# A change to a kernel

A Trainium2 kernel in Tile. Each change is traced through the code before it is run; then its result is given, and at the end why.

## The inputs

From the reference program:

~~~python
D_MODEL = 2048
BATCH = 1
SEQ = 256
DEPTH = 1
DEC_BATCH = 8
DEC_SEQ = 4
PAST_LEN = 2048
PAGE_SIZE = 128
MIX_WIDTH = D_MODEL
GLA_WIDTH = MIX_WIDTH // 2
HGRN_WIDTH = MIX_WIDTH - GLA_WIDTH
GLA_HEADS = 4
GLA_DK = GLA_WIDTH // 2 // GLA_HEADS
GLA_DV = GLA_WIDTH // GLA_HEADS
GLA_RANK = 16
GLA_TAU = 16.0
HGRN_EXPAND = 128
HGRN_HEADS = HGRN_WIDTH // HGRN_EXPAND
HGRN_DI = HGRN_WIDTH // HGRN_HEADS
D_FF = ((8 * D_MODEL // 3 + 255) // 256) * 256
CHUNK = 64
EPS = 1e-6
IN_SIZES = (GLA_HEADS * GLA_DK,
            GLA_HEADS * GLA_DK,
            GLA_WIDTH,
            GLA_RANK,
            GLA_WIDTH,
            HGRN_HEADS * HGRN_EXPAND,
            HGRN_HEADS * HGRN_EXPAND,
            HGRN_WIDTH,
            HGRN_WIDTH)
IN_WIDTH = sum(IN_SIZES)
kernel_name = "hymba_gla_hgrn2_macaron_step"
_drawn_inputs = setup_inputs
def setup_inputs(seed: int = 0) -> dict:
    key = jax.random.key(seed)
    ks = jax.random.split(key, 16)
    f32 = jnp.float32
    def nrm(k, shape, scale):
        return jax.random.normal(k, shape, f32) * scale
    return {
        "x_prompt": nrm(ks[0], (BATCH, SEQ, D_MODEL), 1.0),
        "x_sample": nrm(ks[1], (DEC_BATCH, DEC_SEQ, D_MODEL), 1.0),
        "state_gla": nrm(ks[2], (DEPTH, DEC_BATCH, GLA_HEADS, GLA_DK, GLA_DV), 1.0),
        "state_hgrn": nrm(ks[3], (DEPTH, DEC_BATCH, HGRN_HEADS, HGRN_EXPAND, HGRN_DI), 1.0),
        "norm_gains": 1.0 + nrm(ks[4], (DEPTH, 6, D_MODEL), 0.02),
        "ffn1_w_in": nrm(ks[5], (DEPTH, D_MODEL, 2 * D_FF), D_MODEL ** -0.5),
        "ffn1_w_out": nrm(ks[6], (DEPTH, D_FF, D_MODEL), D_FF ** -0.5),
        "ffn2_w_in": nrm(ks[7], (DEPTH, D_MODEL, 2 * D_FF), D_MODEL ** -0.5),
        "ffn2_w_out": nrm(ks[8], (DEPTH, D_FF, D_MODEL), D_FF ** -0.5),
        "mix_w_in": nrm(ks[9], (DEPTH, D_MODEL, IN_WIDTH), D_MODEL ** -0.5),
        "gla_w_gate_up": nrm(ks[10], (DEPTH, GLA_RANK, GLA_HEADS * GLA_DK), GLA_RANK ** -0.5),
        "gla_b_gate": nrm(ks[11], (DEPTH, GLA_HEADS * GLA_DK), 0.01),
        "gla_norm": 1.0 + nrm(ks[12], (DEPTH, GLA_DV), 0.02),
        "hgrn_gamma": nrm(ks[13], (DEPTH, HGRN_HEADS * HGRN_EXPAND), 0.1),
        "hgrn_norm": 1.0 + nrm(ks[14], (DEPTH, HGRN_DI), 0.02),
        "mix_w_out": nrm(ks[15], (DEPTH, MIX_WIDTH, D_MODEL), MIX_WIDTH ** -0.5),
    }
def setup_inputs(seed=0):
    import zlib
    import numpy as np
    out = dict(_drawn_inputs(seed))
    spreads = {}
    factors = {'gla_b_gate': 8.0, 'gla_norm': 5.893, 'hgrn_norm': 5.808}
    for name, (base, spread) in spreads.items():
        noise = np.random.default_rng([zlib.crc32(name.encode()), seed]).standard_normal(out[name].shape)
        drawn = base * np.exp(spread * noise) if base else spread * noise
        out[name] = __import__('jax').numpy.asarray(drawn.astype(out[name].dtype))
    for name, factor in factors.items():
        out[name] = (out[name] * factor).astype(out[name].dtype)
    return out
~~~

## The kernel

This version passes the check below. Parts that the changes do not touch are left out, as marked.

~~~python
import math
from contextlib import ExitStack
import concourse.bass as bass
import concourse.tile as tile
from concourse import mybir
from concourse.masks import make_identity
from concourse._compat import with_exitstack
F32 = mybir.dt.float32
F32R = mybir.dt.float32r
U8 = mybir.dt.uint8
AF = mybir.ActivationFunctionType
ALU = mybir.AluOpType
PSUM = bass.MemoryType.PSUM
P = 128
TP = 256
TS = 32
T = TP + TS
NB = 8
ST = 4
D = 2048
KT = D // P
DFF = 5632
CH = 512
NCH = DFF // CH
EPS = 1e-6
LEVELS = 8
QSCALE = 128.0 ** -0.5
RAW_BUFS = 3
HL_BUFS = 4
SCAN_LAG = 4
X_EARLY = 12
class Weights:
    def __init__(self, tc, rawp, hlp):
        self.tc, self.nc, self.rawp, self.hlp = tc, tc.nc, rawp, hlp
        self.srcs, self.raws, self.parts = [], {}, {}
        self.loaded = self.split = self.used = 0
        self.extra, self.extra_units = None, ()
        self.behind = None
    def begin_extra(self, pool, units):
        self.extra, self.extra_units = pool, units
    def add(self, src):
        self.srcs.append(src)
    def load(self):
        i, src = self.loaded, self.srcs[self.loaded]
        raw = self.rawp.tile([P, 1024], F32, name=f"raw{i}", tag="raw")
        if isinstance(src, list):
            for c, part in src:
                w = part.shape[2]
                self.nc.sync.dma_start(raw.rearrange("p (a b) -> p a b", b=512)[:, :, c:c + w], part)
        else:
            self.nc.sync.dma_start(raw.rearrange("p (a b) -> p a b", b=src.shape[2]), src)
        self.raws[i] = raw
        self.loaded += 1
    def fill(self):
        while self.loaded < min(len(self.srcs), self.split + RAW_BUFS):
            self.load()
    def part(self):
        for _ in self.pieces(1):
            pass
    def pieces(self, n):
        i = self.split
        raw = self.raws.pop(i)
        pool = self.extra if i in self.extra_units else self.hlp
        h = pool.tile([P, 1024], F32R, name=f"wh{i}", tag="wh")
        l = pool.tile([P, 1024], F32R, name=f"wl{i}", tag="wl")
        self.parts[i] = (h, l)
        self.split += 1
        for c in range(0, 1024, 1024 // n):
            c = slice(c, c + 1024 // n)
            i1 = self.nc.scalar.activation(h[:, c], raw[:, c], AF.Copy).ins
            i2 = self.nc.vector.tensor_tensor(l[:, c], raw[:, c], h[:, c].bitcast(F32), op=ALU.subtract).ins
            yield i1, i2
    def room(self):
        more = self.split in self.extra_units
        held = sum((i in self.extra_units) == more for i in range(self.used, self.split))
        return held < (2 if more else HL_BUFS)
    def ahead(self, most=99):
        if self.behind is not None:
            ins, self.behind = self.behind, None
            with self.tc.issue_after(ins):
                self.ahead(most)
            return
        self.fill()
        while self.split < len(self.srcs) and self.room() and most:
            self.part()
            self.fill()
            most -= 1
    def next(self):
        if self.used >= self.split:
            self.ahead()
        p = self.parts.pop(self.used)
        self.used += 1
        return p
@with_exitstack
def trunk_kernel(ctx, tc, x_prompt, x_sample, state_gla, state_hgrn, norm_gains, f1_in, f1_out, f2_in, f2_out,
# ... lines 96 to 98 left out
    V, S, G, PE = nc.vector, nc.scalar, nc.gpsimd, nc.tensor
    const = ctx.enter_context(tc.tile_pool(name="const", bufs=1))
    xpool = ctx.enter_context(tc.tile_pool(name="xpool", bufs=1))
    rawp = ctx.enter_context(tc.tile_pool(name="rawp", bufs=RAW_BUFS))
    hlp = ctx.enter_context(tc.tile_pool(name="hlp", bufs=HL_BUFS))
    mmp = ctx.enter_context(tc.tile_pool(name="mmp", bufs=5, space=PSUM))
    aux = ctx.enter_context(tc.tile_pool(name="aux", bufs=3, space=PSUM))
    sqp = ctx.enter_context(tc.tile_pool(name="sqp", bufs=2))
    colp = ctx.enter_context(tc.tile_pool(name="colp", bufs=2))
    tables = {AF.Exp: "natural_log_exp_and_others", AF.Ln: "natural_log_exp_and_others",
              AF.Sqrt: "sqrt_and_others", AF.Silu: "silu_and_others"}
    cur = {"set": None, "load": None, "users": []}
    def order(ins, before):
        tc.add_manual_dep(ins, before.name, mybir.DependencyInfo(mybir.DependencyClass.NoSync,
                                                                 mybir.DependencyReason.DATA), reason="act table")
    def act_set(func):
        if cur["set"] != tables[func]:
            ins = S.preload_act_table_set(tables[func]).ins
            for u in cur["users"]:
                order(ins, u)
            cur.update(set=tables[func], load=ins, users=[])
    def act(out, in_, func, **kw):
        act_set(func)
        ins = S.activation(out, in_, func, **kw).ins
        order(ins, cur["load"])
        cur["users"].append(ins)
        return ins
    def mmtile(name):
        return mmp.tile([P, 512], F32, name=name, tag="mm")
    def auxtile(name):
        return aux.tile([P, 512], F32, name=name, tag="aux")
    W = Weights(tc, rawp, hlp)
    def block_units(w, col, k0, nk, width=512):
        per = 1024 // width
        for k in range(k0, k0 + nk, per):
            W.add(w[k * P:(k + per) * P, col:col + width].rearrange("(k p) c -> p k c", p=P))
    def pair_units(w, col0, col1, nk):
        for k in range(0, nk, 2):
            W.add([(256 * i, w[k * P:(k + 2) * P, c:c + 256].rearrange("(k p) c -> p k c", p=P))
                   for i, c in enumerate((col0, col1))])
    def ffn_ops():
        ops = [("in", 0, 1)]
        for c in range(1, NCH - 1):
            ops += [("in", c, 1), ("out", c - 1, 1)]
        return ops + [("in", NCH - 1, 1), ("out", NCH - 2, 2)]
    def ffn_units(w_in, w_out):
        for kind, c, n in ffn_ops():
            if kind == "in":
                block_units(w_in, c * CH, 0, KT)
                block_units(w_in, DFF + c * CH, 0, KT)
            else:
                for o in range(4):
                    block_units(w_out, o * 512, 4 * c, 4 * n)
    HORDER = [("hfq", 0), ("hi", 0), ("hfq", 1), ("hi", 1), ("hfq", 2), ("hfq", 3)]
    def wider(n):
        return {i for i in range(n - 44, n + 4) if i // 2 % 3 == (n + 2) // 2 % 3}
    ffn_units(f1_in[0], f1_out[0])
    mixer_start = len(W.srcs)
    mi = mix_in[0]
    for g in range(2):
# ... lines 159 to 167 left out
    for o in range(4):
        block_units(mix_out[0], o * 512, 0, KT)
    ffn2_start = len(W.srcs)
    ffn_units(f2_in[0], f2_out[0])
    ident = const.tile([P, P], F32, name="ident")
    make_identity(nc, ident)
    onesD = const.tile([P, P], F32, name="onesD")
    G.memset(onesD, 1.0 / D)
    epst = const.tile([P, 1], F32, name="epst")
    G.memset(epst, EPS)
    gate = const.tile([P, 3], F32, name="gate")
    prm = const.tile([P, 111], F32, name="prm")
    hg1 = const.tile([P, 2 * KT], F32, name="hg1")
    lb = const.tile([P, 8], F32, name="lb")
    omlb = const.tile([P, 8], F32, name="omlb")
    AHEAD = 4
    UPDATED = 8
    EARLY = 4
    x = [xpool.tile([P, T], F32, name=f"x{k}") for k in range(KT)]
    y = [xpool.tile([P, T], F32, name=f"y{k}") for k in range(KT)]
    xh = [xpool.tile([P, T], F32R, name=f"xh{k}") for k in range(KT)]
    xl = [xpool.tile([P, T], F32R, name=f"xl{k}") for k in range(KT)]
    rt = xpool.tile([P, T], F32, name="rt")
    rp = xpool.tile([P, T], F32, name="rp")
    acc = xpool.tile([P, T], F32, name="acc")
    def gain(i, k):
        return prm[:, i * KT + k:i * KT + k + 1]
    def split_to(parts, src, col):
        i1 = S.activation(parts[0], src, AF.Copy, scale=col).ins
        i2 = V.scalar_tensor_tensor(parts[1], src, col, parts[0].bitcast(F32), op0=ALU.mult, op1=ALU.subtract).ins
        return i1, i2
    def split_x(gi, k):
        return split_to((xh[k], xl[k]), x[k], gain(gi, k))
    first = ExitStack()
    ldp = first.enter_context(tc.tile_pool(name="ld", bufs=4, side="right"))
    stage = ldp.tile([96, P], F32, name="stage", bufs=1)
    stage2 = ldp.tile([P, P], F32, name="stage2", bufs=1)
    G.memset(stage2, 0.0)
    S.dma_start(stage, norm_gains.rearrange("o g (k p) -> (o g k) p", p=P))
    G.dma_start(stage2[0:4, :], gla_b.rearrange("o (k p) -> (o k) p", p=P))
    G.dma_start(stage2[4:12, :], hgrn_gamma.rearrange("o (k p) -> (o k) p", p=P))
    G.dma_start(stage2[12:14, :], gla_norm.rearrange("o (k p) -> (o k) p", p=P))
    G.dma_start(stage2[14:15, :], hgrn_norm)
    xins = []
    for s in range(4):
        xin = ldp.tile([P, 3, 512], F32, name=f"xin{s}", tag="xin")
        V.memset(xin[:, 2, :], 0.0)
        nc.sync.dma_start(xin[:, 0:2, :], x_prompt[0, :, s * 512:(s + 1) * 512].rearrange("(t p) c -> p t c", p=P))
        nc.sync.dma_start(xin[0:TS, 2, :], x_sample[:, :, s * 512:(s + 1) * 512].rearrange("b t c -> (b t) c"))
        xins.append(xin)
        if s < RAW_BUFS:
            W.load()
    tp = auxtile("tp_prm")
    PE.transpose(tp[:, 0:96], stage, ident[0:96, 0:96])
    V.tensor_copy(prm[:, 0:96], tp[:, 0:96])
    def x_tile(k):
        s, c = k // 4, slice(k % 4 * P, (k % 4 + 1) * P)
        tp = auxtile(f"tp_x{k}")
        for t in range(2):
            PE.transpose(tp[:, t * P:(t + 1) * P], xins[s][:, t, c], ident)
        PE.transpose(tp[:, TP:TP + P], xins[s][:, 2, c], ident)
        if k % 2:
            S.activation(x[k], tp[:, 0:T], AF.Copy)
        else:
            V.tensor_copy(x[k], tp[:, 0:T])
        return split_x(0, k)
    pin = ()
    for k in range(AHEAD):
        if k % 2 == 0:
            unit = W.pieces(2)
        for part in (lambda: x_tile(k), lambda: next(unit)):
            with ExitStack() as es:
                for i in pin:
                    es.enter_context(tc.issue_after(i))
                pin = part()
        if k % 2 == 1:
            W.fill()
    def prm2():
        tp = auxtile("tp_prm2")
        PE.transpose(tp[:, 0:P], stage2, ident)
        V.tensor_copy(prm[:, 96:111], tp[:, 0:15])
    V.tensor_scalar(hg1[:, 0:KT], prm[:, 16:32], 0.5, None, op0=ALU.mult)
    V.tensor_scalar(hg1[:, KT:], prm[:, 80:96], 0.5, None, op0=ALU.mult)
    def lower_bounds():
        gam = prm[:, 100:108]
        V.tensor_tensor(lb, gam, gam, op=ALU.max)
        V.tensor_tensor(lb, gam, lb, op=ALU.subtract)
        act(lb, lb, AF.Exp)
        V.reciprocal(omlb, lb)
        V.tensor_tensor(omlb, lb, omlb, op=ALU.mult)
        V.tensor_tensor(lb, omlb, omlb, op=ALU.subtract)
        V.tensor_scalar(omlb, lb, -1.0, 1.0, op0=ALU.mult, op1=ALU.add)
    def sq_add(src, k, pool=0, late=KT, n=KT):
        sq = acc if k == 0 else sqp.tile([P, T], F32, name="sq", tag="sq")
        if k < late:
            ins = S.activation(sq, src, AF.Square).ins
        else:
            ins = V.tensor_tensor(sq, src, src, op=ALU.mult).ins
        if 0 < k < n:
            (G if k < pool else V).tensor_tensor(acc, acc, sq, op=ALU.add)
        return sq, ins
    def mean_cols(ms, parts, c0, c1, start):
        for i, part in enumerate(parts):
            for t, toks in enumerate(part):
                ins = PE.matmul(ms[:, c0 + t:c0 + t + 1], toks, onesD[:, 0:1], start=start and i + t == 0,
                                stop=i == len(parts) - 1, skip_group_check=True).ins
        rc = colp.tile([P, c1 - c0], F32, name="rc", tag="rc")
        act(rc, ms[:, c0:c1], AF.Sqrt, bias=epst)
        V.reciprocal(rc, rc)
        return rc, ins
    def spread(rc, name):
        ps = auxtile(name)
        for t in range(3):
            eye = ident if t < 2 else ident[:, P - TS:P]
            PE.matmul(ps[:, t * P:min(t * P + P, T)], rc[:, t:t + 1].broadcast_to([P, P]), eye, start=t == 0,
                      stop=True, skip_group_check=True)
        return ps
    def rstd(dst, parts, name):
        ms = auxtile(name)
        for i, part in enumerate(parts):
            PE.matmul(ms[:, 0:T], onesD, part, start=i == 0, stop=i == len(parts) - 1)
        act(dst, ms[:, 0:T], AF.Sqrt, bias=epst)
        return V.reciprocal(dst, dst).ins
    class PreNorm:
        def __init__(self, name, update, ahead):
            self.name, self.update, self.ahead, self.late = name, update, ahead, []
        def tick0(self, k):
            if k + self.ahead < KT:
                self.split = self.update(k + self.ahead)
        def tick1(self, k):
            if k < 8:
                with tc.issue_after(self.split[0]), tc.issue_after(self.split[1]):
                    for j in (2 * k, 2 * k + 1):
                        sq_add(x[j], j)
            if k == 9:
                ins = rstd(rt, (acc,), self.name)
                behind = [G.memset(gate[:, 0:1], 0.0).ins, V.tensor_copy(gate[:, 1:2], epst).ins,
                          S.activation(gate[:, 2:3], epst, AF.Copy).ins]
                with ExitStack() as es:
                    for i in behind:
                        order(i, ins)
                        es.enter_context(tc.issue_after(i))
                    for f in self.late:
                        f()
    class Fill:
        def __init__(self, pool, name, gains, gnext):
            self.gnext, self.name = gnext, name
            self.gains = pool.tile([P, EARLY], F32, name=f"{name}g")
            V.tensor_tensor(self.gains, gains[:, 0:EARLY], prm[:, gnext * KT:gnext * KT + EARLY], op=ALU.mult)
            self.tiles = [[[pool.tile([P, T], F32R, name=f"{name}{n}{p}{k}") for p in "hl"] for k in range(EARLY)]
                          for n in "xy"]
        def old(self):
            for k in range(EARLY):
                split_to(self.tiles[0][k], x[k], gain(self.gnext, k))
        def new(self, k):
            if k < EARLY:
                split_to(self.tiles[1][k], y[k], self.gains[:, k:k + 1])
        def products(self, mm, ps):
            self.ps = auxtile(self.name)
            n = 0
            for dst, parts in ((ps, self.tiles[0]), (self.ps[:, 0:T], self.tiles[1])):
                for k in range(EARLY):
                    for ready in mm(dst, k, parts[k], dst is not ps and k == EARLY - 1):
                        with ExitStack() as es:
                            if n >= 2:
                                es.enter_context(tc.issue_after(self.mean))
                            ready()
                        n += 1
                        if n == 8:
                            self.go()
        def scaled(self):
            self.sum = sqp.tile([P, T], F32, name="fsum", tag="pn")
            S.activation(self.sum, self.ps[:, 0:T], AF.Copy)
            V.tensor_tensor(self.sum, self.sum, self.scale[:, 0:T], op=ALU.mult)
        def total(self, ps):
            V.tensor_tensor(self.sum, self.sum, ps, op=ALU.add)
            return self.sum
    def post_norm(gcol, gnext, lasts, name, fill):
        parts = [[sq[:, c:c + P] for c in (0, P, T - P)] for sq in (acc, *(sq for sq, _ in lasts))]
        rc, fill.mean = mean_cols(auxtile(name), parts, 0, 3, True)
        with tc.issue_after(lasts[-1][1]):
            W.ahead(1)
        def update(k):
            V.tensor_tensor(y[k], y[k], fill.scale[:, 0:T], op=ALU.mult)
            ins = V.scalar_tensor_tensor(x[k], y[k], gcol(k), x[k], op0=ALU.mult, op1=ALU.add).ins
            return *split_x(gnext, k), ins
        def go():
            fill.scale = spread(rc, name + "s")
            for k in range(UPDATED):
                with ExitStack() as es:
                    if k == 1:
                        es.enter_context(tc.issue_after(ins[2]))
                    ins = update(k)
                if k == AHEAD:
                    W.behind = ins[0]
        fill.go = go
        return update
    def block(name, nk, rhs, evac, width=512, tick=None, tail=1, hold=False, most=99, fill=None):
        nf, per = width // P, 1024 // width
        nu = nk // per
        ps = [mmtile(f"{name}_{f}") for f in range(nf)]
        ws = [W.next() for _ in range(EARLY // per)] if fill else []
        def mm3(dst, w, f, k, parts, start, stop):
            c = (k % per) * width + f * P
            yield lambda: PE.matmul(dst, w[0][:, c:c + P], parts[0], start=start, stop=False)
            yield lambda: PE.matmul(dst, w[0][:, c:c + P], parts[1], start=False, stop=False)
            yield lambda: PE.matmul(dst, w[1][:, c:c + P], parts[0], start=False, stop=stop)
        def mm(w, f, k):
            if not fill or f or k >= EARLY:
                for ready in mm3(ps[f][:, 0:T], w, f, k, rhs(k), k == 0, k == nk - 1):
                    ready()
        if fill:
            fill.products(lambda dst, k, parts, stop: mm3(dst, ws[k // per], 0, k, parts, k == 0, stop), ps[0][:, 0:T])
        for u in range(nu - tail):
            w = ws.pop(0) if ws else W.next()
            for k in range(u * per, (u + 1) * per):
                for f in range(nf):
                    mm(w, f, k)
                if tick is not None:
                    tick(k)
            W.ahead(most)
            if fill and u == 5:
                fill.scaled()
        ws = [W.next() for _ in range(tail)]
        for f in range(nf):
            for k in range((nu - tail) * per, nk):
                mm(ws[k // per - (nu - tail)], f, k)
            evac(f, fill.total(ps[f][:, 0:T]) if fill and f == 0 else ps[f][:, 0:T])
        for k in range((nu - tail) * per, nk):
            if tick is not None:
                tick(k)
        if not hold:
            W.ahead()
    def xrhs(k):
        return xh[k], xl[k]
    def ffn(tag, gcol, gnext, pn, before, fill=None):
        final = gnext is None
        border = []
        with ExitStack() as pools:
            fp = pools.enter_context(tc.tile_pool(name=f"ffn{tag}", bufs=2))
            hid, final_tiles = {}, []
            def do_in(c):
                hh = fp.tile([P, 4, T], F32R, name=f"hh{tag}_{c}", tag="hh")
                hl = fp.tile([P, 4, T], F32R, name=f"hl{tag}_{c}", tag="hl")
                hid[c] = (hh, hl)
                gs = []
                def gate(g):
                    def run():
                        V.tensor_tensor(g, g, rt, op=ALU.mult)
                        act(g, g, AF.Silu)
                    return run
                def ev_gate(f, ps):
                    g = fp.tile([P, T], F32, name="g", tag="g", bufs=6)
                    gs.append(g)
                    if c == 0:
                        V.tensor_copy(g, ps)
                        pn.late.append(gate(g))
                    else:
                        V.tensor_tensor(g, ps, rt, op=ALU.mult)
                        act(g, g, AF.Silu)
                def ev_up(f, ps):
                    u = fp.tile([P, T], F32, name="u", tag="u", bufs=3)
                    V.tensor_tensor(u, ps, rt, op=ALU.mult)
                    V.tensor_tensor(u, u, gs[f], op=ALU.mult)
                    S.activation(hh[:, f, :], u, AF.Copy)
                    V.tensor_tensor(hl[:, f, :], u, hh[:, f, :].bitcast(F32), op=ALU.subtract)
                if c == 0:
                    block(f"gate{tag}_0", KT, xrhs, ev_gate, tick=pn.tick0, most=1 if final else 99, fill=fill)
                    before.close()
                    if not final:
                        border.append(Border(mixer_start, hg1, gnext))
                else:
                    block(f"gate{tag}_{c}", KT, xrhs, ev_gate)
                if final and c == 0:
                    last_pool()
                block(f"up{tag}_{c}", KT, xrhs, ev_up, tick=pn.tick1 if c == 0 else None)
            lasts, zs = [], []
            def last_pool():
                zp = pools.enter_context(tc.tile_pool(name="last", bufs=1, side="right", reuse_waits="tile"))
                for n in ("z", "x"):
                    final_tiles.append((zp.tile([P, 2, D], F32, name=f"{n}T"), zp.tile([P, D // 4], F32, name=f"{n}S"),
                                        zp.tile([P, 4, P], F32, name=f"{n}g")))
            def by_token(src, k, dst, _, group):
                tp = auxtile("tp_f")
                for t in range(2):
                    PE.transpose(tp[:, t * P:(t + 1) * P], src[:, t * P:(t + 1) * P], ident)
                S.activation(dst[:, :, k * P:(k + 1) * P], tp[:, 0:TP].rearrange("p (t c) -> p t c", c=P), AF.Copy)
            def samples(j, _, dst, group):
                tp = auxtile("tp_s")
                PE.transpose(tp[:, 0:P], group[:, j, :], ident)
                S.activation(dst[:, j * P:(j + 1) * P], tp[:, 0:P], AF.Copy)
            def do_out(c, n):
                hs = [hid.pop(c + i) for i in range(n)]
                if final:
                    zt, xt = final_tiles
                end = c + n == NCH
                if end:
                    act_set(AF.Sqrt)
                    if not final:
                        border[0].fill.old()
                for o in range(4):
                    def ev(f, ps):
                        k = 4 * o + f
                        if c == 0:
                            S.activation(y[k], ps, AF.Copy)
                        else:
                            V.tensor_tensor(y[k], ps, y[k], op=ALU.add)
                        if end:
                            m = KT - 1 if final else KT - 2
                            sq = sq_add(y[k], k, 0, m - 1, m)
                            if k >= m:
                                lasts.append(sq)
                            if not final:
                                border[0].fill.new(k)
                            else:
                                if k > 1:
                                    by_token(zs.pop(0), k - 2, *zt)
                                z = fp.tile([P, TP], F32, name="z", tag="u", bufs=3)
                                S.activation(z, y[k][:, 0:TP], AF.Copy, scale=gcol(k))
                                S.activation(zt[2][:, f, o * TS:(o + 1) * TS], y[k][:, TP:T], AF.Copy, scale=gcol(k))
                                zs.append(z)
                                if o == 3 and f:
                                    samples(f - 1, *zt)
                    block(f"out{tag}_{c}_{o}", 4 * n, lambda k: [t[:, k % 4, :] for t in hs[k // 4]], ev,
                          tail=2 if end and o == 3 else 1, hold=end and o == 3)
                    k = 4 * (c - 4) + o
                    if final and 0 <= k < KT:
                        G.tensor_copy(xt[2][:, k % 4, k // 4 * TS:(k // 4 + 1) * TS], x[k][:, TP:T])
                        if k >= KT - 4:
# ... lines 497 to 499 left out
            for kind, c, n in ffn_ops():
                do_out(c, n) if kind == "out" else do_in(c)
            if final:
                zt, xt = final_tiles
                def rest(s):
                    if s < 0:
                        by_token(zs.pop(0), KT - 2, *zt)
                        by_token(zs.pop(0), KT - 1, *zt)
                        samples(3, *zt)
                    elif 4 * s >= X_EARLY:
                        for k in range(4 * s, 4 * s + 4):
                            by_token(x[k], k, *xt)
# ... lines 512 to 514 left out
    def finish(last, rest, zt, xt):
        (zT, zS, _), (xT, xS, _) = zt, xt
        ms = auxtile("postf")
        rc, _ = mean_cols(ms, [[sq[:, t * P:(t + 1) * P] for t in range(2)] for sq in (acc, last)], 0, 2, True)
        four = []
        for sq in (acc, last):
            r = sqp.tile([P, 4, TS], F32, name="sq4", tag="pn")
# ... lines 522 to 524 left out
        rcs, _ = mean_cols(ms, four, 2, 3, False)
        def add(z, x, t):
            V.scalar_tensor_tensor(z, z, rc[:, t:t + 1] if t < 2 else rcs, x, op0=ALU.mult, op1=ALU.add)
# ... lines 528 to 538 left out
    def mixer(pn, border):
        with ExitStack() as mx:
            gp = mx.enter_context(tc.tile_pool(name="gp", bufs=2))
            cst = mx.enter_context(tc.tile_pool(name="cst", bufs=1))
            tmp = mx.enter_context(tc.tile_pool(name="tmp", bufs=2))
            sp = []
            def scan_pool():
                border.pools.close()
                sp.append(mx.enter_context(tc.tile_pool(name="scan", bufs=2, side="right", reuse_waits="tile")))
                for i in range(2):
                    its2.append(sp[0].tile([P, 256], F32, name=f"it{i}", bufs=1))
                    vs32.append(sp[0].tile([P, 512], F32, name=f"vs{i}", bufs=1))
                    qm.append(sp[0].tile([P, 9 * 64], F32R, name=f"qm{i}", bufs=1))
            ones = {dv: cst.tile([P, P], F32R, name=f"ones{dv}") for dv in (256, 128)}
            mk = cst.tile([P, 576], U8, name="mk")
            bmask = cst.tile([96, NB], F32, name="bmask")
            sel = cst.tile([P, TS], F32, name="sel")
            its2, vs32, qm = [], [], []
            aw, alr = y[KT - 2:], y[KT - 3]
            ahl = gp.tile([P, 32 * KT + 96], F32R, name="ahl", tag="V")
            Dg = cst.tile([P, 2, 2, P], F32, name="Dg")
            Ds = cst.tile([P, 2, TS], F32, name="Ds")
            Dflat = Dg.rearrange("p i a c -> p (i a) c")
            def setup():
                mi32 = sp[0].tile([P, 576], mybir.dt.int32, name="mi32", tag="E", bufs=3)
                bm32 = tmp.tile([96, NB], mybir.dt.int32, name="bm32", tag="qs")
                araw = tmp.tile([P, KT, 16], F32, name="araw", tag="ls")
# ... lines 566 to 588 left out
            pn.late.append(setup)
            def halves(t, h, right):
                v = t[:, :, 0:T if h <= 2 else TP].rearrange("p a (n two k) -> p a n two k", two=2, k=h)
                return v[:, :, :, 1 if right else 0, :]
            def group_tiles(nm):
                return {n: gp.tile([P, 2, T], F32, name=f"{n}_{nm}", tag=n) for n in ("q", "k", "pre")}
            def by_token(tp, src, src3):
                for t in range(2):
                    PE.transpose(tp[:, t * P:(t + 1) * P], src[:, t * P:(t + 1) * P], ident)
                PE.transpose(tp[0:96, TP:TP + P], src3, ident)
            def stack(dst, tp, low):
                S.activation(dst, tp[0:96, TP:TP + P], AF.Copy)
                r = slice(low, low + TS)
                V.tensor_tensor(dst[r, :], tp[r, TP:TP + P], dst[r, :].bitcast(F32), op=ALU.subtract)
            def vtiles(nm):
                vs32.append(vs32.pop(0))
                return (gp.tile([P, 2, 512], F32, name=f"V{nm}", tag="V"), vs32[-1],
                        gp.tile([96, 512], F32R, name=f"Vs{nm}", tag="Vs"))
            def ev_v(Vt, V32, Vs):
                def ev(f, ps):
                    vt = tmp.tile([P, TP + 96], F32, name="vt", tag="vt")
                    V.tensor_tensor(vt[:, 0:TP], ps[:, 0:TP], rt[:, 0:TP], op=ALU.mult)
                    V.tensor_tensor(vt[:, TP:].rearrange("p (n t) -> p n t", n=3),
                                    ps[:, TP:T].unsqueeze(1).broadcast_to([P, 3, TS]),
                                    rt[:, TP:T].unsqueeze(1).broadcast_to([P, 3, TS]), op=ALU.mult)
                    tp = auxtile("tp_v")
                    by_token(tp, vt, vt[:, TP:])
                    c = slice(f * P, (f + 1) * P)
                    S.activation(Vt[:, 0:2, c], tp[:, 0:TP].rearrange("p (t c) -> p t c", c=P), AF.Copy)
                    S.activation(V32[0:TS, c], tp[0:TS, TP:TP + P], AF.Copy)
                    stack(Vs[:, c], tp, TS)
                return ev
            def log_sigmoid(out, z):
                e = tmp.tile([P, T], F32, name="ls", tag="ls")
                S.activation(e, z, AF.Abs)
                act(e, e, AF.Exp, scale=-1.0)
                act(e, e, AF.Ln, bias=1.0)
                V.scalar_tensor_tensor(out, z, 0.0, e, op0=ALU.min, op1=ALU.subtract)
            def scan(d, Vt, V32, Vs, gla, ytile0, s0, sp_out, ss_out):
# ... lines 628 to 632 left out
                suf = sp[0].tile([P, 2, T], F32, name="suf", tag="suf", bufs=1)
                X = rp[:, 0:2 * P].rearrange("p (a c) -> p a c", c=P)
                loads = [(a, b0) for a in range(2) for b0 in range(0, NB, nb)]
                states = {}
                def load_state():
                    if loads:
                        a, b0 = loads.pop(0)
                        t = sp[0].tile([P, nb, dv], F32, name="s0", tag="s0", bufs=4)
                        nc.sync.dma_start(t, s0[b0:b0 + nb, a].rearrange("b p v -> p b v"))
                        states[a, b0] = t
                def own():
                    ps = auxtile("sc_d")
                    for i in range(2):
                        for a in range(2):
                            c = (i * 2 + a) * P
                            PE.matmul(ps[:, c:c + P], k[:, a, i * P:(i + 1) * P], q[:, a, i * P:(i + 1) * P],
                                      start=c == 0, stop=True, skip_group_check=True)
                    return ps
                def own_put(ps):
                    V.copy_predicated(Dflat, mk[:, 448:576].unsqueeze(1).broadcast_to([P, 4, P]),
                                      ps.rearrange("p (a c) -> p a c", c=P))
                def decay(lv):
                    h = 1 << lv
                    E = sp[0].tile([P, 2, T], F32, name=f"E{lv}", tag="E", bufs=3)
                    act(halves(E, h, True), halves(pre, h, True), AF.Exp, scale=ge)
                    if lv > 0:
                        act(halves(E, h, False), halves(suf, h, False), AF.Exp, scale=ge)
                    V.tensor_tensor(halves(E, h, True), halves(E, h, True), halves(q, h, True), op=ALU.mult)
                    if lv > 0:
                        V.tensor_tensor(halves(E, h, False), halves(E, h, False), halves(k, h, False), op=ALU.mult)
                    return E
                def sums(lv):
                    h = 1 << lv
                    def tot(right):
                        v = halves(pre, h, right)
                        return v[:, :, :, h - 1:h].broadcast_to(v.shape)
                    if lv == 0:
                        G.tensor_copy(halves(suf, h, False), halves(pre, h, True))
                        G.memset(halves(suf, h, True), 0.0)
                    else:
                        G.tensor_tensor(halves(suf, h, False), halves(suf, h, False), tot(True), op=ALU.add)
                    G.tensor_tensor(halves(pre, h, True), halves(pre, h, True), tot(False), op=ALU.add)
                def score(lv, E):
                    h = 1 << lv
                    L = E if lv > 0 else k
# ... lines 678 to 740 left out
                E = sp[0].tile([P, 2, T], F32, name="Ee", tag="E", bufs=3)
# ... lines 742 to 747 left out
                qs = tmp.tile([P, 2, TS], F32, name="qs", tag="qs")
# ... lines 749 to 759 left out
                def key_t(a):
                    tp = auxtile("tp_k")
                    by_token(tp, E[:, a, :], E3[:, a].rearrange("p n t -> p (n t)"))
                    return tp
                def key_e(a, tp):
                    kd = sp[0].tile([P, 2, P], F32, name="kd", tag="kd")
                    ks = sp[0].tile([96, P], F32R, name="ks", tag="ks")
                    V.tensor_copy(kd, tp[:, 0:TP].rearrange("p (t c) -> p t c", c=P))
                    stack(ks, tp, 2 * TS)
                    kds[a] = kd, ks
                def apart(a, b0):
                    src = kds[a][1] if gla else Vs[:, a * P:(a + 1) * P]
                    bd = sp[0].tile([96, nb, P], F32R, name="bd", tag="bd")
                    V.tensor_tensor(bd, src.bitcast(F32).unsqueeze(1).broadcast_to([96, nb, P]),
                                    bmask[:, b0:b0 + nb].unsqueeze(2).broadcast_to([96, nb, P]), op=ALU.mult)
                    bds[a, b0] = bd
# ... lines 776 to 788 left out
                def final(a):
                    kd, vc = kds[a][0], Vt[:, :, a * dv:(a + 1) * dv]
                    ps = auxtile("st")
                    for t in range(2):
                        PE.matmul(ps[:, 0:dv], kd[:, t, :], vc[:, t, :], start=t == 0, stop=t == 1)
                    st = tmp.tile([P, dv], F32, name="st", tag="st")
                    S.activation(st, ps[:, 0:dv], AF.Copy)
                    G.dma_start(sp_out[a], st)
                def halve(a, b0):
                    load_state()
                    s = states[a, b0]
                    for i in range(2):
                        hl = sp[0].tile([P, 512], F32R, name="hl", tag="hl")
                        v = hl.rearrange("p (b two c) -> p b two c", two=2, c=dv)
                        sv = s[:, i * nb // 2:(i + 1) * nb // 2, :]
                        S.activation(v[:, :, 0, :], sv, AF.Copy)
                        V.tensor_tensor(v[:, :, 1, :], sv, v[:, :, 0, :].bitcast(F32), op=ALU.subtract)
                        hls.setdefault((a, b0), []).append(hl)
# ... lines 807 to 827 left out
                def inter_a(a):
                    ss = pos[a][1]
                    its[a] = it = its2[a]
                    S.activation(it[0:2 * TS, 0:dv], ss[0:2 * TS, 0:dv], AF.Copy)
                    if not gla:
                        V.tensor_tensor(it[0:2 * TS, 0:dv], it[0:2 * TS, 0:dv], ss[0:2 * TS, dv:2 * dv], op=ALU.add)
                def inter_b(a):
                    for j in range(nv):
                        c0 = TP + j * TS
                        PE.matmul(pos[a][1][:, c0:c0 + TS], its[a][:, j * P:(j + 1) * P], sel, start=False, stop=True,
                                  skip_group_check=True)
                def norm_a(a):
                    for j in range(nv):
# ... lines 841 to 843 left out
                        sq = sqp.tile([P, T], F32, name="hsq", tag="sq")
# ... lines 845 to 848 left out
                    h = sqp.tile([P, T], F32R, name="nh", tag="pn")
                    l = sqp.tile([P, T], F32R, name="nl", tag="pn")
# ... lines 851 to 853 left out
                def norm_b(a):
                    mss[a] = auxtile("hms")
                    for j in range(2):
                        PE.matmul(mss[a][:, 0:T], ones[dv], sqs[a][j], start=j == 0, stop=j == 1)
                def norm_c(a):
                    r0 = tmp.tile([P, T], F32, name="r0", tag="lsg")
                    r1 = tmp.tile([P, T], F32, name="r1", tag="ls")
                    m = tmp.tile([P, T], F32, name="hm", tag="mx")
# ... lines 862 to 903 left out
            gens, later = [], []
            def tick(k=None):
                due = list(later)
                step(k)
                for f in due:
                    f.pop(0)()
                    if not f:
                        later.remove(f)
            def step(k):
                if k is not None and gens and gens[0][2] and k < SCAN_LAG:
                    return
                while gens:
                    try:
                        next(gens[0][1])
                        return
                    except StopIteration:
                        gens.pop(0)
            def written(i):
                while gens and gens[0][0] <= i or later and i == 9:
                    tick()
            def ev_gla(d, first):
                def ev(f, ps):
                    dst = d["q"][:, f, :] if f < 2 else d["k"][:, f - 2, :]
                    scale = QSCALE if f < 2 else 1.0
                    if first:
                        V.tensor_copy(dst, ps)
                        pn.late.append(lambda: V.scalar_tensor_tensor(dst, dst, scale, rt, op0=ALU.mult, op1=ALU.mult))
                    else:
                        V.scalar_tensor_tensor(dst, ps, scale, rt, op0=ALU.mult, op1=ALU.mult)
                return ev
            def a_lr():
                ps = mmtile("a_lr")
                for k in range(KT):
                    for i, m in enumerate(xrhs(k)):
                        PE.matmul(ps[:, 0:T], ahl[:, 32 * k:32 * k + P], m, start=k + i == 0, stop=k + i == KT)
                V.tensor_tensor(alr[0:32, :], ps[0:32, 0:T], rt[0:32, :], op=ALU.mult)
            def gla_decay(d, g):
                for f in range(2):
                    a = 2 * g + f
                    zp = auxtile("zp")
                    PE.matmul(zp[:, 0:T], aw[g][:, f * P:(f + 1) * P], alr, start=True, stop=True)
                    z = tmp.tile([P, T], F32, name="z", tag="z")
                    V.tensor_scalar(z, zp[:, 0:T], prm[:, 96 + a:97 + a], None, op0=ALU.add)
                    log_sigmoid(d["pre"][:, f, :], z)
            def ev_hgrn(d, g):
                def ev(f, ps):
                    z = tmp.tile([P, T], F32, name="z", tag="z")
                    ls = tmp.tile([P, T], F32, name="lsg", tag="lsg")
# ... lines 952 to 958 left out
                    m = tmp.tile([P, T], F32, name="mx", tag="mx")
# ... lines 960 to 968 left out
            for g in range(2):
# ... lines 970 to 975 left out
                if g == 0:
                    block("v0", KT, xrhs, ev_v(*vt), tick=pn.tick1)
                    lower_bounds()
                    a_lr()
                    gla_decay(d, g)
                else:
                    gla_decay(d, g)
                    block("v1", KT, xrhs, ev_v(*vt), tick=tick)
                gens.append((g, scan(d, *vt, True, 4 * g, state_gla[0][:, 2 * g:2 * g + 2],
                                     sgp[0, 0, 2 * g:2 * g + 2], sgs[0][:, 2 * g:2 * g + 2]), True))
            ds, vts = {}, {}
            for kind, g in HORDER:
                if kind == "hi":
                    written(g)
                    vts[g] = vtiles(f"h{g}")
                    block(f"hi{g}", KT, xrhs, ev_v(*vts[g]), tick=tick)
                else:
                    written(g)
                    ds[g] = group_tiles(f"h{g}")
                    block(f"hfq{g}", KT, xrhs, ev_hgrn(ds[g], g), tick=tick)
                for j in list(ds):
                    if j // 2 in vts:
                        c = slice((j % 2) * 256, (j % 2 + 1) * 256)
                        vt, v32, vs = vts[j // 2]
                        gens.append((2 + j, scan(ds.pop(j), vt[:, :, c], v32[:, c], vs[:, c], False, 8 + 2 * j,
                                                 state_hgrn[0][:, 2 * j:2 * j + 2], shp[0, 0, 2 * j:2 * j + 2],
                                                 shs[0][:, 2 * j:2 * j + 2]), kind == "hfq"))
            def ev_gate(n):
                def ev(f, ps):
                    t = 4 * n + f
                    z = tmp.tile([P, T], F32, name="z", tag="z")
                    V.tensor_tensor(z, ps, rt, op=ALU.mult)
                    if n < 2:
                        s = tmp.tile([P, T], F32, name="lsg", tag="lsg")
# ... lines 1010 to 1017 left out
            def split_y(t):
                S.activation(xh[t], y[t], AF.Copy)
                V.tensor_tensor(xl[t], y[t], xh[t].bitcast(F32), op=ALU.subtract)
            def tick_silu(k):
                if k == 13:
                    written(9)
                    act_set(AF.Silu)
                else:
                    tick(k)
            def tick_last(k):
                if k < 12:
                    split_y(k)
            for n in range(4):
                block(f"gate{n}", KT, xrhs, ev_gate(n), tick=(tick, tick, tick_silu, tick_last)[n])
            for t in range(12, KT):
                split_y(t)
            act_set(AF.Sqrt)
        lasts = []
        border = Border(ffn2_start, prm[:, 3 * KT:], 4)
        border.fill.old()
        for o in range(4):
            def ev(f, ps):
                k = 4 * o + f
                S.activation(y[k], ps, AF.Copy)
                sq = sq_add(y[k], k, 0, KT - 2, KT - 2)
                border.fill.new(k)
                if k >= KT - 2:
                    lasts.append(sq)
            block(f"mo{o}", KT, xrhs, ev, tail=2 if o == 3 else 1, hold=o == 3)
        return post_norm(lambda k: gain(3, k), 4, lasts, "postm", border.fill), border
    class Border:
        def __init__(self, n, gains, gnext):
            self.pools = ExitStack()
            W.begin_extra(self.pools.enter_context(tc.tile_pool(name=f"hx{gnext}", bufs=2, side="right")), wider(n))
            self.fill = Fill(self.pools.enter_context(tc.tile_pool(name=f"fl{gnext}", bufs=1, side="right")),
                             f"fill{gnext}", gains, gnext)
    pn = PreNorm("pre1", x_tile, AHEAD)
    pn.late.append(prm2)
    u, border = ffn(1, lambda k: hg1[:, k:k + 1], 2, pn, first)
    u, border = mixer(PreNorm("pre2", u, UPDATED), border)
    ffn(2, lambda k: hg1[:, KT + k:KT + k + 1], None, PreNorm("pre3", u, UPDATED), border.pools, border.fill)
_INS = ["x_prompt", "x_sample", "state_gla", "state_hgrn", "norm_gains", "ffn1_w_in", "ffn1_w_out", "ffn2_w_in",
        "ffn2_w_out", "mix_w_in", "gla_w_gate_up", "gla_b_gate", "gla_norm", "hgrn_gamma", "hgrn_norm", "mix_w_out"]
_OUTS = [(1, 256, 2048), (8, 4, 2048), (1, 1, 4, 128, 256), (1, 1, 8, 128, 128), (1, 8, 4, 128, 256),
         (1, 8, 8, 128, 128)]
def _masks():
    import numpy as np
    m = np.zeros((128, 584), np.int32)
    s = np.arange(128)[:, None]
    for lv in range(7):
        t = np.array([t for t in range(128) if (t >> lv) & 1])[None, :]
        m[:, lv * 64:(lv + 1) * 64] = (s >> lv) == (t >> lv) - 1
    m[:, 448:576] = np.eye(128)
    m[0:96, 576:] = (s[0:96] % 32 >> 2) == np.arange(8)[None, :]
    return m
def kernel(**inputs):
    import numpy as _np
    import concourse.bacc as _bacc
    import concourse.tile as _tile
    from concourse import mybir as _mybir
    from concourse.bass_utils import run_bass_kernel_spmd as _run
    nc = _bacc.Bacc("TRN2", target_bir_lowering=False, num_devices=1)
    arrays, args = {}, []
    for name in _INS + ["masks"]:
        a = _masks() if name == "masks" else _np.ascontiguousarray(inputs[name])
        arrays[f"in_{name}_dram"] = a
        args.append(nc.dram_tensor(f"in_{name}_dram", a.shape, _mybir.dt.from_np(a.dtype), kind="ExternalInput").ap())
    for i, shape in enumerate(_OUTS):
        args.append(nc.dram_tensor(f"out_{i}_dram", shape, _mybir.dt.float32, kind="ExternalOutput").ap())
    with _tile.TileContext(nc) as tc:
        trunk_kernel(tc, *args)
    r = _run(nc, [arrays], core_ids=[0])
    return tuple(r.results[0][f"out_{i}_dram"] for i in range(len(_OUTS)))
~~~

## The check

Each version is built for the chip and then run in the instruction-level simulator with its race detector on. The run must end, and the outputs must be finite and agree with the reference within bounds. A version can fail by a data race, a semaphore race, a deadlock, NaN or inf, wrong values, a read of memory that it has not written, or a refusal by the build. The simulator fills memory that was never written with NaN and refuses most reads of bytes that still belong to an earlier tile. Tile gives a tile its slot at its first write; tiles of one tag take their slots in the order in which the code first writes them, while other ready work may be reordered; a deadlock over slots is found when the kernel is built. The race detector takes semaphore waits and drains, with what follows from them, as order. Queue order serves between TensorE's matmuls and transposes, except in the row-tile case below; on another engine it does not order a compute instruction's write after an earlier compute instruction's read, whatever the distance. It also counts as data races, when nothing orders them, two engines on one PSUM bank and 32-partition quadrant, reads included; two matmuls from different row tiles of one tiling mode into one bank and quadrant; and two Pool instructions in which different Q7 cores both read or both write the same 16 partitions, the cores being counted from each operand's start partition. A wait on an engine's compute instruction covers its earlier compute instructions. Most reads of SBUF or PSUM bytes last written under another tensor's name are refused, padding included.

## Change 1, to the kernel above

~~~diff
--- before.py
+++ after.py
@@ -28,6 +28,7 @@
 RAW_BUFS = 3
 HL_BUFS = 4
 SCAN_LAG = 4
+WARM = 7
 X_EARLY = 12
 class Weights:
     def __init__(self, tc, rawp, hlp):
@@ -51,6 +52,13 @@
             self.nc.sync.dma_start(raw.rearrange("p (a b) -> p a b", b=src.shape[2]), src)
         self.raws[i] = raw
         self.loaded += 1
+    def load_row(self, k):
+        if k == 0:
+            self.raws[self.loaded] = self.rawp.tile([P, 1024], F32, name=f"raw{self.loaded}", tag="raw")
+        w = self.srcs[self.loaded].shape[2]
+        self.nc.sync.dma_start(self.raws[self.loaded][:, k * w:(k + 1) * w], self.srcs[self.loaded][:, k, :])
+        if (k + 1) * w == 1024:
+            self.loaded += 1
     def fill(self):
         while self.loaded < min(len(self.srcs), self.split + RAW_BUFS):
             self.load()
@@ -180,6 +188,7 @@
     hg1 = const.tile([P, 2 * KT], F32, name="hg1")
     lb = const.tile([P, 8], F32, name="lb")
     omlb = const.tile([P, 8], F32, name="omlb")
+    FIRST = 2
     AHEAD = 4
     UPDATED = 8
     EARLY = 4
@@ -199,7 +208,7 @@
     def split_x(gi, k):
         return split_to((xh[k], xl[k]), x[k], gain(gi, k))
     first = ExitStack()
-    ldp = first.enter_context(tc.tile_pool(name="ld", bufs=4, side="right"))
+    ldp = first.enter_context(tc.tile_pool(name="ld", bufs=8, side="right"))
     stage = ldp.tile([96, P], F32, name="stage", bufs=1)
     stage2 = ldp.tile([P, P], F32, name="stage2", bufs=1)
     G.memset(stage2, 0.0)
@@ -208,46 +217,67 @@
     G.dma_start(stage2[4:12, :], hgrn_gamma.rearrange("o (k p) -> (o k) p", p=P))
     G.dma_start(stage2[12:14, :], gla_norm.rearrange("o (k p) -> (o k) p", p=P))
     G.dma_start(stage2[14:15, :], hgrn_norm)
+    warm = auxtile("warm")
+    for _ in range(WARM):
+        PE.matmul(warm[:, 0:P], onesD, onesD, start=True, stop=True)
     xins = []
-    for s in range(4):
-        xin = ldp.tile([P, 3, 512], F32, name=f"xin{s}", tag="xin")
+    def load_x(j):
+        xin = ldp.tile([P, 3, TP], F32, name=f"xin{j}", tag="xin")
         V.memset(xin[:, 2, :], 0.0)
-        nc.sync.dma_start(xin[:, 0:2, :], x_prompt[0, :, s * 512:(s + 1) * 512].rearrange("(t p) c -> p t c", p=P))
-        nc.sync.dma_start(xin[0:TS, 2, :], x_sample[:, :, s * 512:(s + 1) * 512].rearrange("b t c -> (b t) c"))
+        c = slice(j * TP, (j + 1) * TP)
+        nc.sync.dma_start(xin[:, 0:2, :], x_prompt[0, :, c].rearrange("(t p) c -> p t c", p=P))
+        nc.sync.dma_start(xin[0:TS, 2, :], x_sample[:, :, c].rearrange("b t c -> (b t) c"))
         xins.append(xin)
-        if s < RAW_BUFS:
-            W.load()
+    load_x(0)
+    W.load_row(0)
+    W.load_row(1)
+    load_x(1)
+    W.load()
+    load_x(2)
+    W.load()
+    load_x(3)
+    load_x(4)
     tp = auxtile("tp_prm")
     PE.transpose(tp[:, 0:96], stage, ident[0:96, 0:96])
     V.tensor_copy(prm[:, 0:96], tp[:, 0:96])
     def x_tile(k):
-        s, c = k // 4, slice(k % 4 * P, (k % 4 + 1) * P)
+        xin, c = xins[k // 2], slice(k % 2 * P, (k % 2 + 1) * P)
         tp = auxtile(f"tp_x{k}")
         for t in range(2):
-            PE.transpose(tp[:, t * P:(t + 1) * P], xins[s][:, t, c], ident)
-        PE.transpose(tp[:, TP:TP + P], xins[s][:, 2, c], ident)
-        if k % 2:
-            S.activation(x[k], tp[:, 0:T], AF.Copy)
-        else:
-            V.tensor_copy(x[k], tp[:, 0:T])
-        return split_x(0, k)
-    pin = ()
-    for k in range(AHEAD):
-        if k % 2 == 0:
-            unit = W.pieces(2)
-        for part in (lambda: x_tile(k), lambda: next(unit)):
-            with ExitStack() as es:
-                for i in pin:
-                    es.enter_context(tc.issue_after(i))
-                pin = part()
+            PE.transpose(tp[:, t * P:(t + 1) * P], xin[:, t, c], ident)
+        PE.transpose(tp[:, TP:TP + P], xin[:, 2, c], ident)
+        ins = split_to((xh[k], xl[k]), tp[:, 0:T], gain(0, k))
+        with tc.issue_after(ins[0]), tc.issue_after(ins[1]):
+            if k % 2:
+                S.activation(x[k], tp[:, 0:T], AF.Copy)
+            else:
+                V.tensor_copy(x[k], tp[:, 0:T])
+        return ins
+    unit = []
+    def x_first(k):
+        ins = x_tile(k)
+        if k < 4:
+            if k % 2 == 0:
+                unit.append(W.pieces(2))
+            with tc.issue_after(ins[0]), tc.issue_after(ins[1]):
+                ins = next(unit[-1])
         if k % 2 == 1:
+            if k >= 5:
+                with tc.issue_after(ins[0]), tc.issue_after(ins[1]):
+                    W.ahead(1)
             W.fill()
+            if k // 2 + 5 < KT // 2:
+                load_x(k // 2 + 5)
+        return ins
+    for k in range(FIRST):
+        ins = x_first(k)
+    with tc.issue_after(ins[1]):
+        V.tensor_scalar(hg1[:, 0:KT], prm[:, 16:32], 0.5, None, op0=ALU.mult)
+        V.tensor_scalar(hg1[:, KT:], prm[:, 80:96], 0.5, None, op0=ALU.mult)
     def prm2():
         tp = auxtile("tp_prm2")
         PE.transpose(tp[:, 0:P], stage2, ident)
         V.tensor_copy(prm[:, 96:111], tp[:, 0:15])
-    V.tensor_scalar(hg1[:, 0:KT], prm[:, 16:32], 0.5, None, op0=ALU.mult)
-    V.tensor_scalar(hg1[:, KT:], prm[:, 80:96], 0.5, None, op0=ALU.mult)
     def lower_bounds():
         gam = prm[:, 100:108]
         V.tensor_tensor(lb, gam, gam, op=ALU.max)
@@ -292,8 +322,8 @@
         def __init__(self, name, update, ahead):
             self.name, self.update, self.ahead, self.late = name, update, ahead, []
         def tick0(self, k):
-            if k + self.ahead < KT:
-                self.split = self.update(k + self.ahead)
+            for j in range(k + self.ahead, min(KT, k + self.ahead + 1)):
+                self.split = self.update(j)
         def tick1(self, k):
             if k < 8:
                 with tc.issue_after(self.split[0]), tc.issue_after(self.split[1]):
@@ -432,7 +462,7 @@
                     S.activation(hh[:, f, :], u, AF.Copy)
                     V.tensor_tensor(hl[:, f, :], u, hh[:, f, :].bitcast(F32), op=ALU.subtract)
                 if c == 0:
-                    block(f"gate{tag}_0", KT, xrhs, ev_gate, tick=pn.tick0, most=1 if final else 99, fill=fill)
+                    block(f"gate{tag}_0", KT, xrhs, ev_gate, tick=pn.tick0, most=1 if final else 0, fill=fill)
                     before.close()
                     if not final:
                         border.append(Border(mixer_start, hg1, gnext))
@@ -1051,7 +1081,7 @@
             W.begin_extra(self.pools.enter_context(tc.tile_pool(name=f"hx{gnext}", bufs=2, side="right")), wider(n))
             self.fill = Fill(self.pools.enter_context(tc.tile_pool(name=f"fl{gnext}", bufs=1, side="right")),
                              f"fill{gnext}", gains, gnext)
-    pn = PreNorm("pre1", x_tile, AHEAD)
+    pn = PreNorm("pre1", x_first, FIRST)
     pn.late.append(prm2)
     u, border = ffn(1, lambda k: hg1[:, k:k + 1], 2, pn, first)
     u, border = mixer(PreNorm("pre2", u, UPDATED), border)
~~~

### Trace

1. Hunks in diff order.
- `WARM = 7` is a new constant.
- `load_row` is new. It writes tag "raw" (3 slots of 4096 B) one k row at a time, on the sync queue.
- `FIRST = 2` is new.
- Pool "ld": default bufs goes from 4 to 8, and xin shrinks from [P,3,512] to [P,3,256].
- A new aux PSUM tile "warm" takes seven matmuls.
- Loads are reordered through `load_x`. Three weight units and five xins are issued up front.
- `x_tile` splits straight from PSUM and copies to `x[k]` afterwards. `x_first` adds weight splitting and loads.
- The hg1 writes move ahead of prm2's definition.
- `tick0` becomes a range of one.
- ffn1's first gate block gets `most=0`.
- PreNorm "pre1" uses `x_first, FIRST`.

2. `load_row`. Unit 0 comes from `block_units(w_in, 0, 0, KT)` at width 512, so its shape is [128, 2, 512] and it is not a list. At k=0 the tile raw0 is made, w=512, and columns 0:512 get row 0. (0+1)*512 is not 1024, so `loaded` stays 0. At k=1 columns 512:1024 are written and `loaded` becomes 1. `pieces(2)` reads exactly those halves, all under the name raw0. The bytes equal what `load` would place there. The two `W.load()` calls make raw1 and raw2, so three slots are full and none is over-asked.

3. Does "ld" fit? Old xin: 4 × 3·512·4 = 24576 B. New xin: 8 × 3·256·4 = 24576 B. stage and stage2 keep bufs=1. There is no growth. Eight xins exist in all, so no slot is ever reused.

4. Warm matmuls. `onesD` is written by `G.memset(onesD, 1.0 / D)` well before. The operands are fp32 [128,128] in SBUF and the output is 128 columns of one PSUM bank, which is legal. All seven have start and stop set and write the same columns from one engine. The check accepts queue order between TensorE instructions, and no row tiling is involved. Nothing reads warm, so its slot is free after the seventh. tp_prm and tp_x0 take the other two aux slots, and tp_x1 takes warm's. Any `has_written` state left there meets a transpose, and the Trainium skill's PSUM page says an fp32 group begins cleanly when its first write carries the start flag. No accumulation relies on old bits here.

5. x indices. In `x_tile(k)`, `xins[k // 2]` with column `k % 2 * P` covers x columns k·128 to k·128+127. k=0 uses xin0 0:128, k=7 uses xin3 128:256, and k=15 uses xin7 128:256. Is each xin appended in time? xin0..4 come first. `load_x(k // 2 + 5)` runs at k=1 (5), k=3 (6) and k=5 (7); at k=7 the value 8 is not below 8. xin5 is first used at k=10, so all exist. Slab 2 is memset whole, then rows 0:32 are overwritten by DMA. That is a tracked write after write, so no NaN reaches the transposes.

6. New PSUM operands. `S.activation(parts[0], tp…, scale=gain)` reads PSUM and writes SBUF. The `V.scalar_tensor_tensor` has one tensor input in PSUM (tp), the other in SBUF (`parts[0]`), and an SBUF pointer scalar. The one-PSUM-input limit is met. Values are the same as before, because x was an fp32 copy of tp. gain(0,k) is in `prm[:, 0:96]`, written from tp_prm before.

7. Can ScalarE and VectorE be in the tp bank together? The first S read precedes the V split, since V needs `parts[0]`. For odd k, `S.activation(x[k], tp…)` is a second ScalarE read that could overlap the V split's read. The Trainium skill's PSUM page counts read against read as a collision. `issue_after(ins[1])` gives no help, since it acts on V's own queue. The closing fact is in Tile: its bank tracker serializes any same-bank pair of two engines within a tensor, reads included. The S copy therefore gets a wait on V. For even k the copy is on V behind the V split. The next transpose into the slot waits for all accessors.

8. Weight bookkeeping by hand.
- `x_first(0)`: `W.pieces(2)` is lazy, and its first `next` takes i=0, so split=1.
- `x_first(1)`: second half. `W.fill()` has loaded=3 < 4 and loads raw3 into raw0's slot after its readers.
- Block u=0: `W.next()` has used=0 < split=1. tick0(0) is `x_first(2)`, unit 1 first half, split=2. tick0(1) is `x_first(3)`, second half, then raw4. `W.ahead(0)` only fills.
- u=1: used=1 < 2. `x_first(4)` splits no weight. `x_first(5)` calls `W.ahead(1)`, split=3.
- Middle, u=3: used=3 < 4. `x_first(9)` makes split=5. wh4 reuses wh0, whose matmuls were already traced at u=0.
- u=6: used=6 < 7, and `x_first(15)` makes split=8.
- Tail: `W.next()` uses 7 < 8. The closing `W.ahead()` resumes normal depth.

No unit is read half split, because both halves of unit 1 are traced before u=1. `room()` never finds four held.

9. Are xh and xl ready? k=0,1 are made in the `FIRST` loop. tick0(k) makes k+2 before block step k+2. At k=14 the range is (16,16), and at k=15 it is (17,16), both empty. For other PreNorms the range holds the one old index. `self.split` ends as x_tile(15)'s pair, so tick1's `[0]` and `[1]` are valid. sq_add's read of `x[15]` carries its own data dependency on the later copy.

10. Deadlock on the sync queue? The raw3 DMA waits for unit 0's second half, which is pinned behind x_tile(1), needing only xin0 and aux slots. xin5's DMAs sit behind raw3 but are needed only at k=10. raw4 waits for unit 1, pinned behind x_tile(3), which needs xin1; raw5 waits for unit 2, behind x_tile(5) and xin2. Both xins were queued earlier. Each edge points backward in traced order. The NoSync edges also point only to earlier instructions, and a DMA on sync takes none from pins on S and V.

11. hg1 reads prm 16:32 and 80:96, both written by the tp_prm copy. `ins[1]` from `next` is a VectorE instruction. prm2 writes 96:111 later, disjoint. Its stage2 is in "ld", closed by `before.close()` before prm2 is traced. The tile's release depends on all its accessors, so a successor in those bytes waits. The last xin reader, x_tile(15), is traced before the close.

12. Weighing. Parts of ffn are left out, but the changed block call and its tick are printed. No count, slot, bank or operand fails. The riskiest new access is the odd-k ScalarE read of tp beside the VectorE split, closed by Tile's serialization of two engines in one bank. The second is the one-unit weight lead under `most=0`, closed by the count in step 8. The forecast is a pass.

Verdict before the run: it passes the check (chance of passing: 90 in 100).

### Result

The version passed the check. It also gave the right result on a Trainium2 chip.

## Why change 1 passed

A near version read memory that it had not written, or went out of bounds:

~~~text
RuntimeError: Attempt to read data for sbuf tensor hg1_90 (id: 11) accessed memory that's uninitialized
~~~

From that version to this one:

~~~diff
--- before.py
+++ after.py
@@ -271,11 +271,12 @@
         return ins
     for k in range(FIRST):
-        x_first(k)
+        ins = x_first(k)
+    with tc.issue_after(ins[1]):
+        V.tensor_scalar(hg1[:, 0:KT], prm[:, 16:32], 0.5, None, op0=ALU.mult)
+        V.tensor_scalar(hg1[:, KT:], prm[:, 80:96], 0.5, None, op0=ALU.mult)
     def prm2():
         tp = auxtile("tp_prm2")
         PE.transpose(tp[:, 0:P], stage2, ident)
         V.tensor_copy(prm[:, 96:111], tp[:, 0:15])
-        V.tensor_scalar(hg1[:, 0:KT], prm[:, 16:32], 0.5, None, op0=ALU.mult)
-        V.tensor_scalar(hg1[:, KT:], prm[:, 80:96], 0.5, None, op0=ALU.mult)
     def lower_bounds():
         gam = prm[:, 100:108]
~~~

The easiest break is when `hg1` is filled. Its first reader is not the residual update. It is `Fill.__init__`, which multiplies `gains[:, 0:EARLY]` with `gains` being `hg1`. `border.append(Border(mixer_start, hg1, gnext))` reaches it right after `before.close()`, once `gate1_0` has been traced.

`prm2` runs much later. It sits in `pn.late`, whose callbacks `tick1` runs at k == 9, during the `up1_0` block. The near version wrote both halves of `hg1` inside `prm2`, so in program order the reader came first and no dependency on the writer could exist. Its message, uninitialized data in `hg1_90`, fits that order. It does not name the instruction, so `Fill`'s multiply is the likely reader.

This version places the two `V.tensor_scalar(hg1...` lines straight after the `FIRST` loop, before `ffn` is called. They read `prm` 16:32 and 80:96, already written by `V.tensor_copy(prm[:, 0:96], tp[:, 0:96])`. `prm2` keeps only columns 96:111. `issue_after(ins[1])` adds queue order behind a VectorE split and is not what supplies the data.

The deciding rule comes from the message and the check: bytes must be written before they are read. The reader's place comes from the code.

The trace in hindsight. The forecast was right. Step 11 came nearest: it checked the sources of `hg1` but never named its first reader, `Fill.__init__`, so the main risk was closed only in part.

Step 8, "`room()` never finds four held", is false. After the gate block the closing `W.ahead()` splits units 8 to 11 and stops because `room()` finds four held.

Step 10, x_tile(1) "needing only xin0 and aux slots", is false. Its split also needs `prm`, through `gain(0, 1)`, and its transposes need `ident`.

The pass settles for the simulator the odd-k PSUM reads of step 7, the queue order of step 10 and the late `stage2` read of step 11. The chip run gave the right result.

To carry over. When writes to a parameter tile move into or out of a deferred callback, find the tile's first reader in program order, constructors included, and check that the write is traced before it.
